# A change to a kernel

A Trainium2 kernel in raw Bass. Each change is traced through the code before it is run; then its result is given, and at the end why.

## The inputs

From the reference program:

~~~python
D_MODEL = 1024
BATCH = 1
SEQ = 1024
DEPTH = 1
HEAD_DIM = 64
D_ATTN = D_MODEL // 2
N_HEADS = D_ATTN // HEAD_DIM
DILATED_GROUPS = ((128, 1), (512, 4), (2048, 16))
N_GROUPS = len(DILATED_GROUPS)
N_QKV = 3 * N_GROUPS * N_HEADS * HEAD_DIM
D_HYENA = D_MODEL // 2
HYENA_ORDER = 2
FILTER_EMB = 33
FILTER_WIDTH = 64
DECAY_TARGET = 1e-2
FAST_DECAY_PCT = 0.3
SLOW_DECAY_PCT = 1.5
N_IN = N_QKV + D_ATTN + 3 * D_HYENA + D_HYENA + 2 * D_MODEL
DEEPNORM_ALPHA = (2 * DEPTH) ** 0.25
DEEPNORM_BETA = (8 * DEPTH) ** -0.25
LN_EPS = 1e-5
D_MIX = D_MODEL
SSM_WIDTH = D_MIX // 2
SSM_GROUP = 16
SSM_GROUPS = SSM_WIDTH // SSM_GROUP
SSM_STATE = 64
MLA_HEADS = 4
QK_NOPE = 128
QK_ROPE = 64
QK_DIM = QK_NOPE + QK_ROPE
V_HEAD = 128
MLA_WIDTH = MLA_HEADS * V_HEAD
Q_LORA = 256
KV_LORA = 128
PLE_DIM = 256
ROPE_THETA = 10000.0
Q_BLOCK = 128
RMS_EPS = 1e-6
DT_MIN = 1e-3
DT_MAX = 1e-1
MAX_POS_OFFSET = 4096
DEEPNORM_ALPHA_2 = (2 * DEPTH) ** 0.25
D_IN = sum(IN_SPLITS)
def setup_inputs(seed=0):
    out = dict(first_inputs(seed))
    for name, value in second_inputs(seed + 1).items():
        if name != "x":
            out[name + "_2"] = value
    return out
def setup_inputs(seed=0):
    import zlib
    import numpy as np
    out = dict(_drawn_inputs(seed))
    spreads = {}
    factors = {'b_ada': 4.304,
     'b_in': 5.459,
     'conv_b': 4.704,
     'filt_bias': 3.695,
     'b_out': 8.0,
     'ln_b': 5.656,
     'ln_emb_b_2': 2.901,
     'a_re_2': 64.0,
     'a_im_2': 64.0,
     'log_dt_2': 64.0,
     'b_re_2': 64.0,
     'b_im_2': 64.0,
     'c_re_2': 64.0,
     'c_im_2': 64.0,
     'w_glu_2': 7.655,
     'b_glu_2': 64.0,
     'q_norm_g_2': 8.0,
     'kv_norm_g_2': 8.0,
     'ln_b_2': 2.841}
    for name, (base, spread) in spreads.items():
        noise = np.random.default_rng([zlib.crc32(name.encode()), seed]).standard_normal(out[name].shape)
        drawn = base * np.exp(spread * noise) if base else spread * noise
        out[name] = __import__('jax').numpy.asarray(drawn.astype(out[name].dtype))
    for name, factor in factors.items():
        out[name] = (out[name] * factor).astype(out[name].dtype)
    return out
~~~

## The kernel

This version passes the check below. Parts that the changes do not touch are left out, as marked.

~~~python
import math
from contextlib import ExitStack
from dataclasses import dataclass
from typing import Callable
import numpy as np
import concourse.bass as bass
from concourse import mybir
fp32 = mybir.dt.float32
fp32r = mybir.dt.float32r
i32 = mybir.dt.int32
ALU = mybir.AluOpType
ACT = mybir.ActivationFunctionType
AX = mybir.AxisListType
P = 128
ARENA = 53200
S = 1024
D = 1024
KT = D // P
NT = S // P
# ... lines 20 to 88 left out
class Kernel:
# ... lines 90 to 94 left out
        self.PS = self.ctx.enter_context(nc.psum_tensor("banks", [P, 8, 512], fp32))
# ... lines 96 to 104 left out
    def at(self, off, *dims):
        assert off + int(np.prod(dims)) <= ARENA, (off, dims)
        return self.shaped(self.A[:, off:off + int(np.prod(dims))], dims)
    def part(self, name, off, *dims):
        n = int(np.prod(dims))
        assert off + n <= ARENA, (off, n)
        t = self.nc.alloc_sbuf_tensor_at(name, [P, n], fp32r, offset=self.base + 4 * off)
        return self.shaped(t[:, :], dims)
# ... lines 113 to 128 left out
def split_product(nc, out, lhs, rhs, start, stop):
    (lh, ll), (rh, rl) = lhs, rhs
    nc.tensor.matmul(out, ll, rh, start=start, stop=False)
    nc.tensor.matmul(out, lh, rl, start=False, stop=False)
    return nc.tensor.matmul(out, lh, rh, start=False, stop=stop)
# ... lines 134 to 136 left out
IDENT = 0
COLS1 = 128
COLS2 = COLS1 + 128
MODT = COLS2 + 64
GATE = MODT + 16
# ... lines 142 to 145 left out
HT = 1408
# ... lines 147 to 154 left out
MERGED, WRING = SLOT[5], SLOT[7]
# ... lines 156 to 161 left out
def reduced_sine_argument(nc, link, out, x, k, quarter=0.0, signal=None):
# ... lines 163 to 174 left out
def front(K):
    nc, io, PS = K.nc, K.io, K.PS
# ... lines 177 to 183 left out
    both = lambda slot, i: K.at(SLOT[slot] + CH * i, 2, CH)
    ident, cols1, cols2, modT, gate = K.at(IDENT, P), K.at(COLS1, N_COLS1), K.at(COLS2, 64), K.at(MODT, 16), K.at(GATE, D)
# ... lines 186 to 197 left out
    rows = K.at(o, 2, P); o += 2 * P
# ... lines 199 to 209 left out
    K.h_parts = [(K.part(f"h{c}_hi", HT_HI + 2 * S * c, 2, S), K.part(f"h{c}_rest", HT + 2 * S * c, 2, S)) for c in range(KT // 2)]
# ... lines 211 to 236 left out
    with ExitStack() as ctx:
# ... lines 238 to 244 left out
        var, std, nmr_ready, norm_a = s("var"), s("std"), s("nmr"), s("norm_a")
# ... lines 246 to 251 left out
        w_hi, w_rest, proj_mm, p_ready, conv_done, t_done, row_ready = s("w_hi"), s("w_rest"), s("proj"), s("p"), s("conv"), s("t"), s("row")
# ... lines 253 to 255 left out
        def _(sp):
# ... lines 257 to 266 left out
            sp.dma_start(ident, io["ident"]).then_inc(row1_in, 16)
# ... lines 268 to 284 left out
            for q in range(4):
                sp.dma_start(gate_bias[32 * q:32 * q + 32, :], bcast_rows(io["b_ada"][0, 2 * D + 256 * q:2 * D + 256 * q + 256], 32)).then_inc(bias_in, 16)
# ... lines 287 to 305 left out
            sp.dma_start(gate, bcast_rows(gate_rows[0])).then_inc(gate_in, 16)
# ... lines 307 to 333 left out
        def _(pool):
# ... lines 335 to 340 left out
            def rest(T):
                hi, lo = w_parts[T % 2]
                pool.wait_ge(w_hi, T + 1)
                nc.gpsimd.tensor_tensor(lo, w_slots[:, T % 2, :], hi.bitcast(fp32), ALU.subtract).then_inc(w_rest, 1)
# ... lines 345 to 358 left out
        def _(pe):
# ... lines 360 to 375 left out
            def filter_rows(stage, n):
# ... lines 377 to 383 left out
                elif n == 0:
                    pe.wait_ge(row_ready, 3)
# ... lines 386 to 427 left out
            def inverse(a, l):
# ... lines 429 to 431 left out
                H = spectrum(a, l)
# ... lines 433 to 448 left out
            def project(T, halves=(0, 1), rows=()):
                rows = dict(rows)
                if 0 in halves:
# ... lines 452 to 458 left out
                    if T >= 2:
                        if T - 2 < X2:
                            pe.wait_ge(row_ready, T - 1)
# ... lines 462 to 482 left out
            nc.tensor.transpose(PS[:, 7, 128:256], rows[:, 1, :], ident).then_inc(rows_tr, 1)
# ... lines 484 to 486 left out
            nc.tensor.transpose(PS[:, 7, 0:128], rows[:, 0, :], ident).then_inc(rows_tr, 1)
# ... lines 488 to 532 left out
        def _(act):
# ... lines 534 to 548 left out
            def modulation_rows(pair):
                act.wait_ge(mod_done, pair + 1)
                dst = mod[:, pair * 256:(pair + 1) * 256] if pair < 2 else gate_row
                nc.scalar.copy(dst, PS[:, 2, 0:256]).then_inc(mod_taken, 1)
            def deviations(h):
                act.wait_ge(var, h + 1)
                nc.scalar.activation(rstd[:, 4 * h:4 * h + 4], mv[:, 4 * h:4 * h + 4, 1], ACT.Sqrt).then_inc(std, 1)
# ... lines 556 to 558 left out
            def take_columns(n):
                act.wait_ge(tr_done, n + 1)
                nc.scalar.copy(hT[:, n % 8, n // 8 * 512:(n // 8 + 1) * 512], PS[:, 4 + n % 3, :]).then_inc(xt_taken, 1)
# ... lines 562 to 568 left out
            def round_h(n):
                h, c = n // 4, n % 4
                half = slice(h * 512, (h + 1) * 512)
# ... lines 572 to 575 left out
                nc.scalar.copy(K.h_parts[c][0][:, :, half], hT[:, 2 * c:2 * c + 2, half]).then_inc(h_hi, 1)
            def take_spectrum(stage, l):
# ... lines 578 to 582 left out
                nc.scalar.copy(K.at(SLOT[1] + 2 * CH * l, 2 * CH), flat(PS[:, 4 + 2 * (l % 2):6 + 2 * (l % 2), :])).then_inc(hs_ready, 1)
            def round_weights(T):
                act.wait_ge(w_in[T % 2], 16 * (T // 2 + 1))
                nc.scalar.copy(w_parts[T % 2][0], w_slots[:, T % 2, :]).then_inc(w_hi, 1)
            def take_rows(T):
# ... lines 588 to 593 left out
                last.then_inc(row_ready, 1)
            def take_projection(T):
# ... lines 596 to 608 left out
                for h in range(2):
                    act.wait_ge(proj_mm, 2 * T + h + 1)
                    half = slice(h * 512, (h + 1) * 512)
# ... lines 612 to 625 left out
            def take_inverse(a, l):
# ... lines 627 to 630 left out
                if a == 0:
                    nc.scalar.copy(dst, src).then_inc(iv_ready, 1)
# ... lines 633 to 650 left out
            act.dma_start(rows[47:63, 1, :], io["b_ada"][:, 0:2 * D].rearrange("o (n p) -> (o n) p", p=P)).then_inc(row1_in, 16)
# ... lines 652 to 704 left out
        def _(dve):
            chain = Count(order)
            def link(ins, signal=None):
                signal = signal or chain
                signal.by(ins)
                dve.wait_ge(signal.sem, signal.n)
# ... lines 711 to 721 left out
            def statistics(i):
                dve.wait_ge(x_in[i // 2], 16)
                nc.vector.bn_stats(stats[:, i, 0:6], xr[i // 4][:, i % 4, 0:512])
                link(nc.vector.bn_stats(stats[:, i, 6:12], xr[i // 4][:, i % 4, 512:1024]))
# ... lines 726 to 729 left out
            def reciprocals(h):
                part = slice(4 * h, 4 * h + 4)
                dve.wait_ge(std, h + 1)
# ... lines 733 to 780 left out
            def multiply(a, l):
                H = spectrum(a, l)
                hr, hi = H[:, 0, :], H[:, 1, :]
# ... lines 784 to 835 left out
            def rest_of_h(n):
                h, c = n // 4, n % 4
                hi, lo = K.h_parts[c]
                half = slice(h * 512, (h + 1) * 512)
                dve.wait_ge(h_hi, n + 1)
                nc.vector.tensor_tensor(lo[:, :, half], hT[:, 2 * c:2 * c + 2, half], hi[:, :, half].bitcast(fp32), ALU.subtract).then_inc(h_rest, 1)
            def rest_of_weights(T):
                dve.wait_ge(w_hi, T + 1)
                hi, lo = w_parts[T]
                nc.vector.tensor_tensor(lo, w_slots[:, T, :], hi.bitcast(fp32), ALU.subtract).then_inc(w_rest, 1)
# ... lines 846 to 915 left out
            dve.wait_ge(row_ready, 4)
# ... lines 917 to 929 left out
            dve.wait_ge(row_ready, 8)
# ... lines 931 to 970 left out
VECS = 1408 + 64
STEPS = VECS + 7 * D
def dilated_attention(K):
    nc, io, PS = K.nc, K.io, K.PS
# ... lines 975 to 1002 left out
    hT, cols1, ident = K.at(HT, KT, S), K.at(COLS1, N_COLS1), K.at(IDENT, P)
# ... lines 1004 to 1039 left out
        rows = [("v", j + 1, n) for n in range(4)] if j + 1 < pairs else []
# ... lines 1041 to 1045 left out
    with ExitStack() as ctx:
# ... lines 1047 to 1059 left out
        def _(sp):
# ... lines 1061 to 1085 left out
            for k in range(KT):
                sp.dma_start(K.at(WOUT + k * D, D), wout[:, k, :]).then_inc(K.wout_in[k], 16)
            for n, v in enumerate((io["b_out"][0], io["ln_g"][0], io["ln_b"][0], io["ln_emb_g_2"], io["ln_emb_b_2"])):
                sp.dma_start(K.at(VECS + n * D, D), bcast_rows(v)).then_inc(K.vec_in, 16)
        @block.gpsimd
        def _(pool):
            def rest(kind, T):
                pool.wait_ge(w_hi, turn(kind, T))
                hi, lo = (w_parts if kind == "w" else wy_parts)[T % 2]
                raw = (w_slots if kind == "w" else wy_slots)[:, T % 2, :]
                nc.gpsimd.tensor_tensor(lo, raw, hi.bitcast(fp32), ALU.subtract).then_inc(w_rest, 1)
# ... lines 1097 to 1242 left out
        def _(act):
            def round_weights(T):
                act.wait_ge(w_in[T % 2], 16 * ((T - TILES - 1) // 2 + 1))
                nc.scalar.copy(w_parts[T % 2][0], w_slots[:, T % 2, :]).then_inc(w_hi, 1)
            def round_branch_weights(m):
# ... lines 1248 to 1250 left out
                nc.scalar.copy(wy_parts[m % 2][0], wy_slots[:, m % 2, :]).then_inc(w_hi, 1)
            def take_projection(n):
# ... lines 1253 to 1265 left out
                func = ACT.Sigmoid if T >= QKV + 9 else ACT.Silu if t == 9 and T < QKV else ACT.Identity
                nc.scalar.activation(dst, src, func, bias=cols1[:, c:c + 1]).then_inc(proj_ready, 1)
            def exponentials(j, u):
# ... lines 1269 to 1271 left out
                st = st_b if strided else st_a
                act.wait_ge(nm_ready, U + 1)
                for h in range(2):
                    last = nc.scalar.activation(sb[:, h, 0:n], sb[:, h, 0:n], ACT.Exp, bias=nm[:, u % 2, h:h + 1], scale=0.125,
                                                accum_out=st[:, i, 2 + h:3 + h])
                last.then_inc(exp_done, 1)
            def take_output(j, q):
                act.wait_ge(pv_done, UNITS * j + 4 * q + 4)
                nc.scalar.copy(oT[:, 1 - q // 2, q % 2 * 512:(q % 2 + 1) * 512], PS[:, 4 + q % 2, :]).then_inc(o_ready, 1)
            round_weights(TILES + 1)
            act.wait_ge(K.yhy_out, 16)
            for j in range(pairs):
# ... lines 1284 to 1302 left out
                if j == 0:
                    act.wait_ge(sel_in, 32)
                    nc.scalar.copy(sel[0:36, :, :], sel_raw[0:36, :, :]).then_inc(sel_ready, 1)
                    act.wait_ge(sel_ready, 1)
                nc.scalar.copy(wrow[0:36, :], flat(PS[0:36, 4:6, :])).then_inc(wrow_hi, 1)
                for n in more[18:20]:
                    take_projection(n)
            def round_branch(raw, parts, c):
                nc.scalar.copy(parts[c][0], raw[c]).then_inc(y_hi, 1)
            def gate(v):
                nc.scalar.activation(v, v, ACT.Sigmoid).then_inc(sig_ready, 1)
# ... lines 1314 to 1323 left out
            gate(merged[:, 0, :])
            gate(merged[:, 1, :])
# ... lines 1326 to 1329 left out
            gate(merged[:, 2, :])
            gate(merged[:, 3, :])
            take_projection(2 * (QKV + 11) + 1)
            round_branch_weights(1)
            for k in range(4, KT):
                gate(merged[:, k, :])
            gate(gates[0])
# ... lines 1337 to 1358 left out
        def _(dve):
            chain = Count(order)
            diff, weighed, outputs = Count(comb_d), Count(wts_ready), Count(y_ready)
            def link(ins, signal=chain):
                signal.by(ins)
                dve.wait_ge(signal.sem, signal.n)
            def take_scores(j, u):
# ... lines 1366 to 1369 left out
                st = st_b if strided else st_a
# ... lines 1371 to 1375 left out
                for h in range(2):
                    nc.vector.tensor_tensor_reduce(out=sb[:, h, 0:n], in0=PS[:, h, 0:n], in1=bias[:, h, col:col + n],
                                                   scale=1.0, scalar=-3e38, op0=ALU.add, op1=ALU.max, accum_out=st[:, i, h:h + 1]).then_inc(s_taken, 1)
# ... lines 1379 to 1381 left out
                nc.vector.tensor_scalar(nm[:, u % 2, :], st[:, i, 0:2], -0.125, None, ALU.mult).then_inc(nm_ready, 1)
# ... lines 1383 to 1447 left out
            def branch_rest(raw, parts, n):
                hi, lo = parts[n % 2]
                dve.wait_ge(y_hi, n + 1)
                nc.vector.tensor_tensor(lo, raw[n % 2], hi.bitcast(fp32), ALU.subtract).then_inc(y_rest, 1)
            branch_rest(yhy_raw, yhy_parts, 0)
            branch_rest(yhy_raw, yhy_parts, 1)
            for m in range(32):
                k, half = m % 16 // 2, slice(m % 2 * 512, (m % 2 + 1) * 512)
# ... lines 1456 to 1459 left out
                out = merged[:, k, half]
                if m < 16:
                    dve.wait_ge(sig_ready, k + 1)
                    nc.vector.tensor_tensor(out, PS[:, m % 4, :], out, ALU.mult).then_inc(merged_ready, 1)
                else:
                    gate = gates[k][:, half]
                    if k:
                        dve.wait_ge(proj_ready, projected(QKV + 8 + k))
                    else:
                        dve.wait_ge(sig_ready, KT + 1)
                    link(nc.vector.tensor_tensor(gate, PS[:, m % 4, :], gate, ALU.mult))
                    dve.wait_ge(merged_ready, m - 15)
                    nc.vector.tensor_tensor(out, out, gate, ALU.add).then_inc(merged_ready, 1)
X2T = 11648
X2R = X2T + 8192
LATW = X2R
LAT = X2R + KT * 448
LATS = LAT + NT * 448
# ... lines 1478 to 1487 stand in the diff
        self.link(nc.vector.reciprocal(st[:, 15:16], st[:, 15:16]))
        self.link(nc.vector.scalar_tensor_tensor(row, row, st[:, 12:13], gamma, ALU.subtract, ALU.mult))
        self.link(nc.vector.scalar_tensor_tensor(row, row, st[:, 15:16], beta, ALU.mult, ALU.add), *([final] if final else []))
TC = 8
NCH = S // TC
S5M, QTAP, S5S = VECS, VECS + 4096, 10688
S5T, S5W, S5TMP, S5U, S5X, S5G, S5B = 28032, 32128, 36224, 38272, 42368, 46464, 50560
EARLY = 28544
def output_and_states(K):
    nc, io, PS = K.nc, K.io, K.PS
    vec = K.at(VECS, 5, D)
    xin = K.at(VECS + 5 * D, 2, D)
    work = K.at(VECS + 7 * D, 2, D)
    stat = K.at(S5T, 16)
    gate, merged, ident, cols2 = K.at(GATE, D), K.at(MERGED, KT, S), K.at(IDENT, P), K.at(COLS2, 64)
    wout = K.at(WOUT, KT, D)
    x2r, x2T = K.at(X2R, NT, D), K.at(X2T, KT, S)
# ... lines 1505 to 1530 left out
    K.x2_rows = nc.dram_tensor("x2_rows", (P, NT * D), fp32, kind="Internal").ap()
    over_c = lambda a: a.unsqueeze(2).to_broadcast([P, 16, 16])
    y_bank = [2, 3, 4, 5, 6, 7, 2, 3]
    with ExitStack() as ctx:
        s = lambda n: K.sem("os_" + n)
        x_in, mm, t_read, x_used, order = [s("x_in0"), s("x_in1")], s("mm"), s("t_read"), s("x_used"), s("order")
        var, std, row_ready, tr, tr_taken = s("var"), s("std"), s("row"), s("tr"), s("tr_taken")
        rows_out, lat_in, lat_mm, lat_ready = s("rows_out"), s("lat_in"), s("lat_mm"), s("lat")
        wxs_in, b_in, c_in, ds_in, aorder = s("wxs_in"), s("b_in"), s("c_in"), s("ds_in"), s("aorder")
        c_tr, c_ready, xs_mm, xs_ready, u_tr, u_ready = s("c_tr"), s("c_ready"), s("xs_mm"), s("xs_ready"), s("u_tr"), s("u_ready")
# ... lines 1541 to 1551 left out
        def _(sp):
# ... lines 1553 to 1556 left out
            def spill(r):
                sp.wait_ge(row_ready, r + 1)
                sp.dma_start(K.x2_rows[:, r * D:(r + 1) * D], x2r[:, r, :]).then_inc(rows_out, 16)
# ... lines 1560 to 1585 left out
        def _(pe):
# ... lines 1587 to 1596 left out
            def to_columns(r):
                pe.wait_ge(row_ready, r + 1)
                for g in range(2):
# ... lines 1600 to 1602 left out
                    for i in range(4):
                        k = 4 * g + i
                        last = nc.tensor.transpose(PS[:, 4 + n % 4, i * P:(i + 1) * P], x2r[:, r, k * P:(k + 1) * P], ident)
# ... lines 1606 to 1628 left out
            for n in range(2):
                for q in range(4):
                    last = nc.tensor.transpose(PS[:, 6 + n, q * P:(q + 1) * P], craw[:, n, q, :], ident)
# ... lines 1632 to 1636 left out
            for n in range(8):
                q, g2 = n // 2, n % 2
                for i in range(4):
                    g = 2 * (4 * q + i) + g2
                    last = nc.tensor.transpose(PS[:, n, i * P:(i + 1) * P], xs[:, g, :, :], ident)
                last.then_inc(u_tr, 1)
            pe.wait_ge(wt_ready, 1)
            for n in range(8):
                pe.wait_ge(u_ready, n + 1)
                q, ri = n // 2, n % 2
                for i in range(4):
                    last = nc.tensor.transpose(PS[:, n, i * P:(i + 1) * P], (WTr, WTi)[ri][:, 4 * q + i, :, :], ident)
                last.then_inc(w_tr, 1)
            pe.wait_ge(kb_ready, 1)
            for n in range(8):
                pe.wait_ge(w_ready, n + 1)
                q, g2 = n // 2, n % 2
                half = slice(64 * g2, 64 * g2 + 64)
                for i in range(4):
                    j = 4 * q + i
                    nc.tensor.matmul(PS[0:16, n, i * P:(i + 1) * P], kB[half, 0, j, :], QR[half, j, 0:8, :], start=True, stop=False)
                    last = nc.tensor.matmul(PS[0:16, n, i * P:(i + 1) * P], kB[half, 1, j, :], QN[half, j, 0:8, :], start=False, stop=True)
                last.then_inc(k_mm, 1)
            for n in range(8):
                pe.wait_ge(k_ready, n + 1)
                q, ri = n // 2, n % 2
                for i in range(4):
                    j = 4 * q + i
                    for g2 in range(2):
                        half = slice(64 * g2, 64 * g2 + 64)
                        last = nc.tensor.matmul(PS[half, n, i * P:(i + 1) * P], W[:, j, ri, half], U[:, g2, j, :], start=True, stop=True)
# ... lines 1668 to 1674 left out
            def outputs(q):
# ... lines 1676 to 1681 left out
                for i in range(4):
# ... lines 1683 to 1685 left out
                    for state, taps in ((G[0], QR), (G[1], QN)):
                        for g2 in range(2):
                            half = slice(64 * g2, 64 * g2 + 64)
                            last = nc.tensor.matmul(out(g2, i), state[half, j, :], taps[half, j, 1:9, :], start=False, stop=(taps is QN))
# ... lines 1690 to 1703 left out
        def _(act):
            def take_columns(r):
                for g in range(2):
                    n = 2 * r + g
                    act.wait_ge(tr, n + 1)
                    nc.scalar.copy(x2T[:, 4 * g:4 * g + 4, r:S:8], PS[:, 4 + n % 4, :].rearrange("p (a b) -> p a b", b=P)).then_inc(tr_taken, 1)
            def deviation(n):
                act.wait_ge(var, n + 1)
                nc.scalar.activation(stat[:, 15:16], stat[:, 14:15], ACT.Sqrt).then_inc(std, 1)
            def take_inputs(t):
                act.wait_ge(xs_mm, t + 1)
                nc.scalar.copy(xs[:, :, t, :], PS[:, t % 6, :].rearrange("p (g c) -> p g c", c=16)).then_inc(xs_ready, 1)
# ... lines 1716 to 1735 left out
            for n in range(8):
# ... lines 1737 to 1739 left out
                nc.scalar.copy(U[:, n % 2, 4 * (n // 2):4 * (n // 2) + 4, :], PS[:, n, :].rearrange("p (a b) -> p a b", b=P)).then_inc(u_ready, 1)
            for n in range(8):
                act.wait_ge(w_tr, n + 1)
                nc.scalar.copy(W[:, 4 * (n // 2):4 * (n // 2) + 4, n % 2, :], PS[:, n, :].rearrange("p (a b) -> p a b", b=P)).then_inc(w_ready, 1)
            for n in range(8):
                act.wait_ge(k_mm, n + 1)
                nc.scalar.copy(Ksb[0:16, n % 2, 4 * (n // 2):4 * (n // 2) + 4, :], PS[0:16, n, :].rearrange("p (a b) -> p a b", b=P)).then_inc(k_ready, 1)
            act.wait_ge(rows_out, 16 * NT)
            for i in range(NT):
# ... lines 1749 to 1753 left out
                nc.scalar.copy(lat[:, i, :], PS[:, i % 2, 0:448]).then_inc(lat_ready, 1)
# ... lines 1755 to 1770 left out
        def _(dve):
            chain = Count(order)
            def link(ins, signal=chain):
                signal.by(ins)
                dve.wait_ge(signal.sem, signal.n)
# ... lines 1776 to 1834 left out
            norm = RowNorm(nc, dve, link, stat, Count(var), std)
# ... lines 1836 to 1845 left out
            for r in range(NT):
                dve.wait_ge(x_in[r % 2], 16 * (r // 2 + 1))
                row = x2r[:, r, :]
# ... lines 1849 to 1940 left out
YG, YGT, YST, GMT, SECW = 28032, 32128, 36224, 40320, 44416
# ... lines 1942 to 1953 left out
def project_second(K, gelu_done, y_ready, lat_ready):
    nc, io, PS = K.nc, K.io, K.PS
    ident, cols2, x2T = K.at(IDENT, P), K.at(COLS2, 64), K.at(X2T, KT, S)
    cqT, ckvT, kr_parts = K.at(CQT, 2, S), K.at(CKVT, S), K.part("key_rope", KRT, S)
    K.kr_parts = kr_parts
# ... lines 1959 to 1967 left out
    sg = K.at(YG, 2, 512)
# ... lines 1969 to 2006 left out
    def remainders(pool):
        for T in range(8):
            pool.wait_ge(w_hi, T + 1)
            hi, lo = w_split[w_at(T)]
            nc.gpsimd.tensor_tensor(lo, w_raw[w_at(T)], hi.bitcast(fp32), ALU.subtract).then_inc(w_rest, 1)
    def products(pe):
# ... lines 2013 to 2038 left out
        nc.tensor.transpose(PS[:, 7, 0:NT], posf[0:NT, :], ident[0:NT, 0:NT]).then_inc(pos_tr, 1)
# ... lines 2040 to 2060 left out
    def round_columns(k):
        nc.scalar.copy(x_parts[k][0], x2T[:, k, :]).then_inc(x_hi, 1)
    def round_weights(act, T):
        act.wait_ge(w_in[T % 2], 16 * (T // 2 + 1))
        nc.scalar.copy(w_split[w_at(T)][0], w_raw[w_at(T)]).then_inc(w_hi, 1)
    def evictions(act):
# ... lines 2067 to 2076 left out
        for n in range(8):
# ... lines 2078 to 2080 left out
            nc.scalar.copy(dst, PS[:, y_tr_bank[n], :].rearrange("p (a b) -> p a b", b=P)).then_inc(y_taken, 1)
# ... lines 2082 to 2088 left out
        nc.scalar.activation(rinv, rinv, ACT.Sqrt).then_inc(rms_ready, 1)
        for n in range(8):
# ... lines 2091 to 2094 left out
            nc.scalar.activation(sg[:, n % 2, :], PS[:, 6 + h, :], ACT.Sigmoid, bias=cols2[:, 32 + c:33 + c]).then_inc(glu_sig, 1)
# ... lines 2096 to 2103 left out
    def rest_of_columns(dve, k):
        hi, lo = x_parts[k]
        dve.wait_ge(x_hi, rounded.index(k) + 1)
        nc.vector.tensor_tensor(lo, x2T[:, k, :], hi.bitcast(fp32), ALU.subtract).then_inc(x_rest, 1)
    def vectors(dve):
        chain = Count(order)
        def link(ins, signal=chain):
            signal.by(ins)
            dve.wait_ge(signal.sem, signal.n)
# ... lines 2113 to 2140 left out
        for n in range(8):
# ... lines 2142 to 2147 left out
            nc.vector.tensor_tensor(d, d, sg[:, n % 2, :], ALU.mult).then_inc(ys_ready, 1)
# ... lines 2149 to 2155 left out
def latent_attention(K):
    nc, io, PS = K.nc, K.io, K.PS
    ident = K.at(IDENT, P)
# ... lines 2159 to 2175 left out
    K.y_raw = [K.at(place, 2, S) for place in (YST, YST + 2 * S, YMT, YMT + 2 * S)]
    K.o_raw = [K.at(X2R + 2 * D * i, 2, D) for i in range(4)]
    K.y_parts = [(K.part(f"so_y{i}_hi", y_places[i], 2, S), K.part(f"so_y{i}_rest", place, 2, S))
                 for i, place in enumerate((YST, YST + 2 * S, YMT, YMT + 2 * S))]
    K.o_parts = [(K.part(f"so_o{i}_hi", X2T + 2 * D * i, 2, D), K.part(f"so_o{i}_rest", X2R + 2 * D * i, 2, D)) for i in range(4)]
# ... lines 2181 to 2202 left out
    def up_parts(h, n):
        hi, lo = (qn, kn, qr)[n // 2][h % 2]
        cols = slice(n % 2 * 512, n % 2 * 512 + 512)
        return hi[:, cols], lo[:, cols]
    with ExitStack() as ctx:
# ... lines 2208 to 2214 left out
        def _(sp):
            sp.dma_start(causal, io["causal"]).then_inc(causal_in, 16)
            w_out = io["w_out_2"][0].rearrange("(k p) n -> p k n", p=P)
            sp.dma_start(K.at(X2R, 3, D), w_out[:, 0:3, :]).then_inc(wout_in, 16)
            sp.dma_start(K.at(X2R + 4 * D, 3, D), w_out[:, 4:7, :]).then_inc(wout_in, 16)
            sp.wait_ge(v_mm, NT)
            sp.dma_start(K.at(X2R + 3 * D, D), w_out[:, 3, :]).then_inc(wout_in, 16)
            sp.wait_ge(t_done, up_job[MLA_HEADS - 1, 3] + 1)
            sp.dma_start(K.at(X2R + 7 * D, D), w_out[:, 7, :]).then_inc(wout_in, 16)
            sp.wait_ge(wout_in, 64)
        @block.gpsimd
        def _(pool):
            for j in range(2):
                nc.gpsimd.memset(qr[j][1][64:128, :].bitcast(fp32), 0.0).then_inc(rest_clear, 1)
            for i in range(2):
                for j, (raw, (hi, lo)) in enumerate(((K.y_raw[i], K.y_parts[i]), (K.o_raw[i], K.o_parts[i]))):
                    pool.wait_ge(mix_hi, 2 * i + j + 1)
                    nc.gpsimd.tensor_tensor(lo, raw, hi.bitcast(fp32), ALU.subtract)
        @block.tensor
        def _(pe):
# ... lines 2235 to 2245 left out
            def scores(u):
# ... lines 2247 to 2253 left out
                rows = slice(i * P, (i + 1) * P)
# ... lines 2255 to 2265 left out
            def project_up(g):
# ... lines 2267 to 2269 left out
                out, cols = PS[:, 4 + g % 2, :], slice(n % 2 * 512, n % 2 * 512 + 512)
# ... lines 2271 to 2275 left out
                else:
                    for i in range(4):
                        row = rope_rows[h // 2][:, 4 * (n % 2) + i, h % 2, :]
                        for half in (slice(0, 64), slice(64, 128)):
                            last = nc.tensor.matmul(PS[half, 4 + g % 2, i * P:(i + 1) * P], row, ident, start=True, stop=True)
                last.then_inc(t_done, 1)
            def transposes(g):
# ... lines 2283 to 2285 left out
                for b in range(b0, b1):
                    src = sb[:, which % 2, b * P:(b + 1) * P] if kind == "p" else orow[:, b, :]
                    last = nc.tensor.transpose(PS[:, 4 + g % 2, (b - b0) * P:(b - b0 + 1) * P], src, ident)
# ... lines 2289 to 2318 left out
        def _(act):
            for i in range(NT):
                act.wait_ge(v_mm, i + 1)
                nc.scalar.copy(vr[:, i, :], PS[:, i % 4, :]).then_inc(v_ready, 1)
            def round_up(g):
                _, h, n, _ = t_jobs[g]
                act.wait_ge(t_done, g + 1)
                nc.scalar.copy(up_parts(h, n)[0], PS[:, 4 + g % 2, :]).then_inc(up_hi, 1)
            for g in range(UPS):
                round_up(g)
            for step in range(len(units) + 2):
# ... lines 2330 to 2349 left out
                if LAST + 1 <= step < LAST + 5:
                    i, j = divmod(step - LAST - 1, 2)
                    raw, (hi, _) = (K.o_raw[i], K.o_parts[i]) if j else (K.y_raw[i], K.y_parts[i])
                    nc.scalar.copy(hi, raw).then_inc(mix_hi, 1)
        @block.vector
        def _(dve):
            chain = Count(order)
            def link(ins, signal=chain):
                signal.by(ins)
                dve.wait_ge(signal.sem, signal.n)
# ... lines 2360 to 2374 left out
            def rest_of_up(g):
                _, h, n, _ = t_jobs[g]
                dve.wait_ge(up_hi, UPS * h + n + 1)
                hi, lo = up_parts(h, n)
                half = slice(0, 64 if n >= 4 else P)
                nc.vector.tensor_tensor(lo[half, :], PS[half, 4 + g % 2, :], hi[half, :].bitcast(fp32), ALU.subtract).then_inc(t_taken, 1)
# ... lines 2381 to 2383 left out
            def take(g, dst, gate=None):
                dve.wait_ge(t_done, g + 1)
                src = PS[:, 4 + g % 2, 0:dst.shape[1]]
                if gate is None:
                    nc.vector.tensor_copy(dst, src).then_inc(t_taken, 1)
                else:
                    nc.vector.tensor_tensor(dst, src, gate, ALU.mult).then_inc(t_taken, 1)
# ... lines 2391 to 2410 left out
                    nc.vector.reciprocal(rl[:, u:u + 1], l[:, u:u + 1]).then_inc(rl_ready, 1)
                if step >= 2 and units[step - 2][1] == NT - 1:
                    h = units[step - 2][0]
                    for n, g in enumerate(range(out_job[h], out_job[h] + 2)):
                        take(g, ymT[:, h, n * 512:(n + 1) * 512], gmT[:, h, n * 512:(n + 1) * 512])
                if next_up(step) is not None:
                    rest_of_up(next_up(step))
def second_output(K):
    nc, io, PS = K.nc, K.io, K.PS
    ident = K.at(IDENT, P)
    x2r = K.at(YG, NT, D)
    y_parts, o_parts = K.y_parts, K.o_parts
    o = GMT + 4 * 2 * S
    places = [o + D * i for i in range(3)] + [VECS + D * i for i in range(4)] + [ROPE]
    assert o + 3 * D <= ARENA and VECS + 4 * D <= YMT and YST + 4 * S <= GMT
# ... lines 2426 to 2432 stand in the diff
    flat = lambda banks: banks.rearrange("p a b -> p (a b)")
# ... lines 2434 to 2441 stand in the diff
        def _(pool):
            for r in range(NT):
                pool.dma_start(x2r[:, r, :], K.x2_rows[:, r * D:(r + 1) * D]).then_inc(row_in[r], 16)
        @block.sync
# ... lines 2446 to 2452 stand in the diff
                sp.dma_start(vec[:, n, :], bcast_rows(io[name][0])).then_inc(vec_in, 16)
            for r in range(NT):
                sp.wait_ge(row_ready, r + 1)
                sp.dma_start(out_class[:, r, :], x2r[:, r, :]).then_inc(K.out_done, 16)
            sp.wait_ge(K.out_done, 16 * NT)
        @block.tensor
        def _(pe):
            def mixed(r, k, h):
                return split_product(nc, PS[:, 2 * (r % 4) + h, :], tuple(v[:, k % 2, r:S:8] for v in y_parts[k // 2]),
                                     tuple(v[:, k % 2, h * 512:(h + 1) * 512] for v in o_parts[k // 2]), k == 0, k == KT - 1)
            for k in range(KT):
                if k >= 4 and k % 2 == 0:
                    pe.wait_ge(rest_ready, k - 2)
                for r in range(4):
                    for h in range(2):
# ... lines 2468 to 2490 stand in the diff
                    pe.wait_ge(sig, r)
# ... lines 2492 to 2518 stand in the diff
                nc.scalar.copy(y_parts[i][0], K.y_raw[i]).then_inc(hi_ready, 1)
                nc.scalar.copy(o_parts[i][0], K.o_raw[i]).then_inc(hi_ready, 1)
# ... lines 2521 to 2545 stand in the diff
            def link(ins, signal=chain):
                signal.by(ins)
                dve.wait_ge(signal.sem, signal.n)
            norm = RowNorm(nc, dve, link, stat, Count(var), std)
            u, used, rows = Count(u_ready), Count(pp_used), Count(row_ready)
            for i in range(2, 4):
# ... lines 2552 to 2574 stand in the diff
                link(nc.vector.tensor_tensor(x2r[:, r, :], x2r[:, r, :], sg[:, r % 2, :], ALU.add))
# ... lines 2576 to 2581 stand in the diff
        steps = [lambda: front(K),
                 lambda: dilated_attention(K),
                 lambda: output_and_states(K),
                 lambda: latent_attention(K),
                 lambda: second_output(K)]
        for step in steps:
            step()
            K.end_phase()
INPUTS = ["x", "c", "w_ada", "b_ada", "w_in", "b_in", "conv_w", "conv_b", "filt_w1", "filt_b1", "filt_w2", "filt_b2",
          "filt_w3", "filt_b3", "filt_w4", "filt_freq", "filt_bias", "w_proj_attn", "w_proj_hyena", "w_out", "b_out",
          "ln_g", "ln_b", "p_2", "positions_2", "ln_emb_g_2", "ln_emb_b_2", "w_in_2", "a_re_2", "a_im_2", "log_dt_2",
          "b_re_2", "b_im_2", "c_re_2", "c_im_2", "d_skip_2", "w_glu_2", "b_glu_2", "q_norm_g_2", "w_uq_2",
          "kv_norm_g_2", "w_ukv_2", "w_out_2", "w_pg_2", "w_pp_2", "ln_g_2", "ln_b_2"]
def kernel(**inputs):
    import concourse.bacc as bacc
    from concourse.bass_utils import run_bass_kernel_spmd as run
# ... lines 2598 to 2603 left out
    io["out"] = nc.dram_tensor("out_x", (1, S, D), fp32, kind="ExternalOutput").ap()
# ... lines 2605 to 2607 left out
~~~

## The check

Each version is built for the chip and then run in the instruction-level simulator with its race detector on. The run must end, and the outputs must be finite and agree with the reference within bounds. A version can fail by a data race, a semaphore race, a deadlock, NaN or inf, wrong values, a read of memory that it has not written, or a refusal by the build. The simulator fills memory that was never written with NaN and refuses most reads of bytes that still belong to an earlier tile.

## Change 1, to the kernel above

~~~diff
--- before.py
+++ after.py
@@ -1478,10 +1478,12 @@
 class RowNorm:
     def __init__(self, nc, dve, link, stat, var_signal, std_sem):
         self.nc, self.dve, self.link, self.stat, self.var, self.std = nc, dve, link, stat, var_signal, std_sem
-    def __call__(self, row, gamma, beta, final=None):
+    def statistics(self, row, h):
+        self.link(self.nc.vector.bn_stats(self.stat[:, 6 * h:6 * h + 6], row[:, 512 * h:512 * h + 512]))
+    def __call__(self, row, gamma, beta, final=None, measured=False):
         nc, st = self.nc, self.stat
-        self.link(nc.vector.bn_stats(st[:, 0:6], row[:, 0:512]))
-        self.link(nc.vector.bn_stats(st[:, 6:12], row[:, 512:1024]))
+        for h in range(0 if measured else 2):
+            self.statistics(row, h)
         self.link(nc.vector.bn_aggr(st[:, 12:14], st[:, 0:12]))
         self.link(nc.vector.tensor_scalar(st[:, 14:15], st[:, 13:14], 1e-5, None, ALU.add), self.var)
         self.dve.wait_ge(self.std, self.var.n)
@@ -2426,7 +2428,9 @@
     wpg = [K.at(place, D) for place in places]
     g_parts = [(K.part(f"so_g{k}_hi", X2T + D * k, D), K.part(f"so_g{k}_rest", place, D)) for k, place in enumerate(places)]
     stat = K.at(ROPE + D, 16)
-    prow, pT, wpp, vec = K.at(X2R, NT, 256), K.at(X2R + 2048, 2, NT, P), K.at(X2R + 4096, 2, D), K.at(X2R + 6144, 2, D)
+    prow, wpp, vec = K.at(X2R, NT, 256), K.at(X2R + 4096, 2, D), K.at(X2R + 6144, 2, D)
+    p_parts = K.part("so_p_hi", X2R + 2048, 2, NT, P), K.part("so_p_rest", GMT + 2 * S, 2, NT, P)
+    wpp_parts = K.part("so_wpp_hi", GMT + 4 * S, 2, D), K.part("so_wpp_rest", X2R + 4096, 2, D)
     u_parts = [(K.part(f"so_u{j}_hi", YST + 2 * D * j, D), K.part(f"so_u{j}_rest", YST + 2 * D * j + D, D)) for j in range(2)]
     sg = K.at(GMT, 2, D)
     out_class = io["out"][0].rearrange("(n r) d -> n r d", r=8)
@@ -2434,8 +2438,9 @@
     with ExitStack() as ctx:
         s = lambda n: K.sem("so_" + n)
         wpp_in, p_in, vec_in, order, hi_ready, rest_ready, g_hi, g_rest = (s(n) for n in ("wpp_in", "p_in", "vec_in", "order", "hi", "rest", "g_hi", "g_rest"))
-        p_tr, p_taken, mix, u_ready, ut, u_hi, u_rest, pg, pp, sig, pp_used, var, std, row_ready = (s(n) for n in (
-            "p_tr", "p_taken", "mix", "u", "ut", "u_hi", "u_rest", "pg", "pp", "sig", "pp_used", "var", "std", "row"))
+        p_tr, mix, u_ready, ut, u_hi, u_rest, pg, pp, sig, pp_used, var, std, row_ready = (s(n) for n in (
+            "p_tr", "mix", "u", "ut", "u_hi", "u_rest", "pg", "pp", "sig", "pp_used", "var", "std", "row"))
+        mix_last, p_hi, p_rest, wpp_hi, wpp_rest = s("mix_last"), s("p_hi"), s("p_rest"), s("wpp_hi"), s("wpp_rest")
         row_in, wpg_in = [s(f"row_in{r}") for r in range(NT)], [s(f"wpg_in{k}") for k in range(KT)]
         block = ctx.enter_context(nc.Block())
         @block.gpsimd
@@ -2446,7 +2451,7 @@
         def _(sp):
             for k in range(KT):
                 sp.dma_start(wpg[k], io["w_pg_2"][0, k * P:(k + 1) * P, :]).then_inc(wpg_in[k], 16)
-            sp.wait_ge(mix, NT)
+            sp.wait_ge(mix_last, KT)
             sp.dma_start(prow, io["p_2"][0, 0].rearrange("(n r) e -> n r e", r=8)).then_inc(p_in, 16)
             sp.dma_start(wpp, io["w_pp_2"][0].rearrange("(k p) n -> p k n", p=P)).then_inc(wpp_in, 16)
             for n, name in enumerate(("ln_g_2", "ln_b_2")):
@@ -2468,23 +2473,52 @@
                         last = mixed(r, k, h)
                     if k == KT - 1:
                         last.then_inc(mix, 1)
-            for r in range(4, NT):
+            for r in range(4, NT - 1):
                 pe.wait_ge(u_ready, r - 3)
                 for h in range(2):
                     for k in range(KT):
                         last = mixed(r, k, h)
                 last.then_inc(mix, 1)
             def to_columns(r):
-                pe.wait_ge(u_ready, 8 if r < 2 else r + 1)
+                pe.wait_ge(u_ready, 5 + r if r < 2 else r + 1)
                 if r >= 2:
                     pe.wait_ge(u_rest, r - 1)
                 for k in range(KT):
                     last = nc.tensor.transpose(PS[:, 2 * (r % 2) + k // 4, k % 4 * P:(k % 4 + 1) * P], x2r[:, r, k * P:(k + 1) * P], ident)
                 last.then_inc(ut, 1)
+            def gate(r, k, h):
+                return split_product(nc, PS[:, 4 + h, :], tuple(v[:, k * P:(k + 1) * P] for v in u_parts[r % 2]),
+                                     tuple(v[:, h * 512:(h + 1) * 512] for v in g_parts[k]), k == 0, k == KT - 1)
+            def side_columns(n):
+                k, h = n // 2, n % 2
+                if n == 0:
+                    pe.wait_ge(p_in, 16)
+                    pe.wait_ge(u_ready, NT)
+                if n >= 2:
+                    pe.wait_ge(p_rest, n - 1)
+                for i in range(4):
+                    last = nc.tensor.transpose(PS[:, 6 + h, i * P:(i + 1) * P], prow[:, 4 * h + i, k * P:(k + 1) * P], ident)
+                last.then_inc(p_tr, 1)
+            def side_product(r):
+                if r == 0:
+                    pe.wait_ge(wpp_rest, 1)
+                    pe.wait_ge(p_rest, 4)
+                else:
+                    pe.wait_ge(pp_used, r)
+                for h in range(2):
+                    for k in range(2):
+                        last = split_product(nc, PS[:, 6 + h, :], tuple(v[:, k, r, :] for v in p_parts),
+                                             tuple(v[:, k, h * 512:(h + 1) * 512] for v in wpp_parts), k == 0, k == 1)
+                last.then_inc(pp, 1)
             to_columns(0)
             to_columns(1)
-            for r in range(NT):
-                if 1 <= r < NT - 1:
+            pe.wait_ge(u_ready, NT - 4)
+            for k in range(KT):
+                for h in range(2):
+                    last = mixed(NT - 1, k, h)
+                last.then_inc(mix_last, 1)
+            for r in range(NT - 1):
+                if r >= 1:
                     to_columns(r + 1)
                 pe.wait_ge(u_rest, r + 1)
                 if r >= 1:
@@ -2492,27 +2526,27 @@
                 for k in range(KT):
                     if r == 0:
                         pe.wait_ge(g_rest, k + 1)
+                    if r == 0 and k == 6:
+                        side_columns(0)
+                        side_columns(1)
+                    if r == 1 and k == 4:
+                        side_product(0)
                     for h in range(2):
-                        last = split_product(nc, PS[:, 4 + h, :], tuple(v[:, k * P:(k + 1) * P] for v in u_parts[r % 2]),
-                                             tuple(v[:, h * 512:(h + 1) * 512] for v in g_parts[k]), k == 0, k == KT - 1)
+                        last = gate(r, k, h)
                 last.then_inc(pg, 1)
                 if r == 0:
-                    pe.wait_ge(p_in, 16)
-                    for n in range(4):
-                        k, h = n // 2, n % 2
-                        if n >= 2:
-                            pe.wait_ge(p_taken, n - 1)
-                        for i in range(4):
-                            last = nc.tensor.transpose(PS[:, 6 + h, i * P:(i + 1) * P], prow[:, 4 * h + i, k * P:(k + 1) * P], ident)
-                        last.then_inc(p_tr, 1)
-                    pe.wait_ge(wpp_in, 16)
-                    pe.wait_ge(p_taken, 4)
+                    side_columns(2)
+                    side_columns(3)
                 else:
-                    pe.wait_ge(pp_used, r)
-                for h in range(2):
-                    for k in range(2):
-                        last = nc.tensor.matmul(PS[:, 6 + h, :], pT[:, k, r, :], wpp[:, k, h * 512:(h + 1) * 512], start=(k == 0), stop=(k == 1))
-                last.then_inc(pp, 1)
+                    side_product(r)
+            pe.wait_ge(u_rest, NT)
+            pe.wait_ge(sig, NT - 1)
+            for h in range(2):
+                for k in range(KT):
+                    last = gate(NT - 1, k, h)
+                last.then_inc(pg, 1)
+                if h == 0:
+                    side_product(NT - 1)
         @block.scalar
         def _(act):
             for i in range(2, 4):
@@ -2521,25 +2555,38 @@
             def round_columns(r):
                 act.wait_ge(ut, r + 1)
                 nc.scalar.copy(u_parts[r % 2][0], flat(PS[:, 2 * (r % 2):2 * (r % 2) + 2, :])).then_inc(u_hi, 1)
-            act.wait_ge(mix, NT)
             for k in range(KT):
-                if k == 1:
-                    round_columns(0)
+                act.wait_ge(mix_last, k + 1)
                 act.wait_ge(wpg_in[k], 16)
                 nc.scalar.copy(g_parts[k][0], wpg[k]).then_inc(g_hi, 1)
-            round_columns(1)
-            for n in range(4):
+                if k in (1, 3):
+                    round_columns(k // 2)
+            def take_side_columns(n):
                 act.wait_ge(p_tr, n + 1)
-                nc.scalar.copy(pT[:, n // 2, 4 * (n % 2):4 * (n % 2) + 4, :], PS[:, 6 + n % 2, :].rearrange("p (a b) -> p a b", b=P)).then_inc(p_taken, 1)
-            for r in range(NT):
+                nc.scalar.copy(p_parts[0][:, n // 2, 4 * (n % 2):4 * (n % 2) + 4, :], PS[:, 6 + n % 2, :].rearrange("p (a b) -> p a b", b=P)).then_inc(p_hi, 1)
+            act.wait_ge(wpp_in, 16)
+            nc.scalar.copy(wpp_parts[0], wpp).then_inc(wpp_hi, 1)
+            take_side_columns(0)
+            take_side_columns(1)
+            for r in range(NT - 1):
                 act.wait_ge(pg, r + 1)
                 if r >= 2:
                     act.wait_ge(pp_used, r - 1)
                 nc.scalar.activation(sg[:, r % 2, :], flat(PS[:, 4:6, :]), ACT.Sigmoid).then_inc(sig, 1)
+                if r == 0:
+                    take_side_columns(2)
+                    take_side_columns(3)
                 if r + 2 < NT:
                     round_columns(r + 2)
                 act.wait_ge(var, r + 1)
                 nc.scalar.activation(stat[:, 15:16], stat[:, 14:15], ACT.Sqrt).then_inc(std, 1)
+            for h in range(2):
+                act.wait_ge(pg, NT + h)
+                if h == 0:
+                    act.wait_ge(pp_used, NT - 2)
+                nc.scalar.activation(sg[:, 1, h * 512:(h + 1) * 512], PS[:, 4 + h, :], ACT.Sigmoid).then_inc(sig, 1)
+            act.wait_ge(var, NT)
+            nc.scalar.activation(stat[:, 15:16], stat[:, 14:15], ACT.Sqrt).then_inc(std, 1)
         @block.vector
         def _(dve):
             chain = Count(order)
@@ -2552,23 +2599,37 @@
                 for j, (raw, (hi, lo)) in enumerate(((K.y_raw[i], y_parts[i]), (K.o_raw[i], o_parts[i]))):
                     dve.wait_ge(hi_ready, 2 * (i - 2) + j + 1)
                     nc.vector.tensor_tensor(lo, raw, hi.bitcast(fp32), ALU.subtract).then_inc(rest_ready, 1)
-            for r in range(NT):
+            def add_rows(r):
                 dve.wait_ge(row_in[r], 16)
-                dve.wait_ge(mix, r + 1)
+                if r < NT - 1:
+                    dve.wait_ge(mix, r + 1)
+                else:
+                    dve.wait_ge(mix_last, KT)
                 link(nc.vector.scalar_tensor_tensor(x2r[:, r, :], x2r[:, r, :], ALPHA, flat(PS[:, 2 * (r % 4):2 * (r % 4) + 2, :]), ALU.mult, ALU.add), u)
             def rest_of_columns(r):
                 hi, lo = u_parts[r % 2]
                 dve.wait_ge(u_hi, r + 1)
                 nc.vector.tensor_tensor(lo, flat(PS[:, 2 * (r % 2):2 * (r % 2) + 2, :]), hi.bitcast(fp32), ALU.subtract).then_inc(u_rest, 1)
+            def rest_of_side_columns(n):
+                hi, lo = (v[:, n // 2, 4 * (n % 2):4 * (n % 2) + 4, :] for v in p_parts)
+                dve.wait_ge(p_hi, n + 1)
+                nc.vector.tensor_tensor(lo, PS[:, 6 + n % 2, :].rearrange("p (a b) -> p a b", b=P), hi.bitcast(fp32), ALU.subtract).then_inc(p_rest, 1)
+            for r in range(NT - 1):
+                add_rows(r)
             for k in range(KT):
-                if k == 1:
-                    rest_of_columns(0)
+                if k == KT - 1:
+                    add_rows(NT - 1)
                 hi, lo = g_parts[k]
                 dve.wait_ge(g_hi, k + 1)
                 nc.vector.tensor_tensor(lo, wpg[k], hi.bitcast(fp32), ALU.subtract).then_inc(g_rest, 1)
-            rest_of_columns(1)
+                if k in (1, 3):
+                    rest_of_columns(k // 2)
+            dve.wait_ge(wpp_hi, 1)
+            nc.vector.tensor_tensor(wpp_parts[1], wpp, wpp_parts[0].bitcast(fp32), ALU.subtract).then_inc(wpp_rest, 1)
+            for n in range(4):
+                rest_of_side_columns(n)
             dve.wait_ge(vec_in, 32)
-            for r in range(NT):
+            for r in range(NT - 1):
                 dve.wait_ge(sig, r + 1)
                 dve.wait_ge(pp, r + 1)
                 link(nc.vector.tensor_tensor(sg[:, r % 2, :], flat(PS[:, 6:8, :]), sg[:, r % 2, :], ALU.mult), used)
@@ -2576,6 +2637,15 @@
                 if r + 2 < NT:
                     rest_of_columns(r + 2)
                 norm(x2r[:, r, :], vec[:, 0, :], vec[:, 1, :], rows)
+            row = x2r[:, NT - 1, :]
+            dve.wait_ge(pp, NT)
+            for h in range(2):
+                half = slice(h * 512, (h + 1) * 512)
+                dve.wait_ge(sig, NT + h)
+                link(nc.vector.tensor_tensor(sg[:, 1, half], PS[:, 6 + h, :], sg[:, 1, half], ALU.mult))
+                link(nc.vector.tensor_tensor(row[:, half], row[:, half], sg[:, 1, half], ALU.add))
+                norm.statistics(row, h)
+            norm(row, vec[:, 0, :], vec[:, 1, :], rows, measured=True)
 def hybrid_kernel(nc, io):
     K = Kernel(nc, io)
     with K.ctx:
~~~

### Trace

1. The hunks in order.
- `RowNorm`: the two `bn_stats` move into `statistics(row, h)`, and `measured=True` skips them.
- Buffers: `pT` goes. `p_parts` (hi X2R+2048, rest GMT+2S) and `wpp_parts` (hi GMT+4S, rest X2R+4096 over `wpp`) arrive.
- Semaphores: `p_taken` goes; `mix_last`, `p_hi`, `p_rest`, `wpp_hi`, `wpp_rest` come.
- SP: waits `mix_last` 8 instead of `mix` 8.
- PE: row 7's mix (banks 6,7) moves after `to_columns(0/1)`; side transposes and products move into the gate loop; the last gate runs by halves.
- ACT: weight rounding follows `mix_last`; `round_columns` at k=1,3; the last sigmoid is in halves.
- DVE: `add_rows(7)` moves to k=7; side remainders are added; the last row is in halves.

2. Addresses. X2R = 11648+8192 = 19840. `prow` is X2R..+2048, `p_hi` +2048..+4096, `wpp` and its rest +4096..+6144, `vec` +6144..+8192, ending at 28032 = YG. `sg` is GMT..+2048, `p_rest` +2048..+4096, `wpp_hi` +4096..+6144 = 46464, below o = 48512, where the first `wpg` place begins. No two new buffers overlap, except the intended in-place `wpp` remainder.

3. Can mixing rows find its banks free? Rows 0 to 3 use banks 0-7. Rows 4,5,6 wait `u_ready` 1,2,3 and use banks 0-5. Row 7 uses banks 6,7 after `pe.wait_ge(u_ready, NT - 4)` = 4, the read of row 3. `to_columns(0)` writes banks 0,1 after `u_ready` 5, the read of row 4's mix; `to_columns(1)` writes banks 2,3 after 6. These are exactly the counts needed.

4. Does ACT overwrite operands of row 7's mix? `g_parts[k][0]` is X2T+D*k, which is the slab `o_parts[k//2][0][:, k%2]`. ACT waits `mix_last` k+1, incremented by the last matmul of that k; matmuls complete in program order, as the Trainium skill's TensorE page states. Rows 0 to 6 were issued before. At k=7 the wait is 8, and the PE loop increments 8 times.

5. `round_columns(0)` at k=1 writes YST..+1024, and DVE writes +1024..+2048 after `u_hi` 1. That is `so_y0_rest`, holding k=0 and 1 (2S long). `mix_last` 2 has been seen, so both are consumed. `round_columns(1)` at k=3 writes YST+2048 on, and DVE +3072: `so_y1_rest`, k=2 and 3, with `mix_last` 4 seen. Both are covered, the second halves through `u_hi`.

6. Who still reads the GMT region? `y_places` is on left-out lines. Any hi part of y is read by `mixed` in this phase. ACT writes `wpp_hi` after `mix_last` 8. DVE writes `p_rest` after `add_rows(7)`, which waits `mix_last` 8. ACT writes `sg` after its own wait of 8. Wherever these parts lie, the writes come after every mix. The SP loads of `prow`, `wpp` and `vec` over the o remainders also wait 8.

7. Gate row 0 writes banks 4,5, last filled by `mixed(6)`. Does anything wait for `u_ready` 7 first? The line is `pe.wait_ge(g_rest, k + 1)`: DVE issues `g_rest` 1 only after `add_rows(6)`, whose `link(..., u)` waits `u_ready` 7. The order is transitive.

8. `side_columns(0)` at r=0, k=6 waits `p_in` 16 and `u_ready` 8. DVE reaches `add_rows(7)` at its k=7, after `g_rest` 7; it needs only `row_in[7]` and `mix_last` 8. There is no cycle. Banks 6,7 are then free. The open groups are in banks 4,5, so a transpose into 6,7 clears no bits of theirs.

9. Side chain by hand. ACT: `g_hi` 8, `wpp_in`, `wpp_hi` 1, `p_tr` 1 and 2 give `p_hi` 1 and 2. DVE: `wpp_rest` 1, `p_rest` 1,2. PE finishes gate 0 (`pg` 1), then `side_columns(2)` waits `p_rest` 1 and (3) waits 2, so bank 6 and bank 7 are each read by both engines before reuse. ACT then does sigmoid 0, takes `p_tr` 3,4; DVE gives `p_rest` 3,4. PE at r=1, k=4 waits `wpp_rest` 1 and `p_rest` 4 and issues `pp` 1. Could PE be stuck before that? It needs `ut` 3's waits (`u_ready` 3, `u_rest` 1), `u_rest` 2 (given at DVE k=3) and `sig` 1 (given before ACT's side copies). All come without `pp`.

10. DVE r=0 takes `sig` 1, `pp` 1, gives `pp_used` 1, then waits `u_hi` 3, which ACT gives after `ut` 3 from PE's r=1 start. ACT waits `var` 1 only after that. PE's `side_product(1)` waits `pp_used` 1. Middle, r=4: `to_columns(5)` waits `u_rest` 4, given by DVE at r=1; the gate waits `u_rest` 5 (DVE r=2) and `sig` 4; `side_product(4)` waits `pp_used` 4 (DVE r=3). At r=6: `to_columns(7)` waits `u_rest` 6 from DVE r=3. Progress continues.

11. `u_parts` reuse: `round_columns(r+2)` follows `pg` r+1, so gate r has finished reading. For row 7 in slot 1, ACT saw `pg` 6, gate 5.

12. Tail. PE waits `u_rest` 8 and `sig` 7, so banks 4,5 have been read. Half 0 gives `pg` 8; `side_product(7)` waits `pp_used` 7, and DVE supplies exactly seven; `pp` 8; half 1 gives `pg` 9. ACT reads bank 4 at `pg` 8 while PE writes bank 5: different banks, so the collision warning on the PSUM page does not apply. `sig` becomes 8 then 9; DVE waits 8 and 9. The last writes of `sg[1]` follow ACT's earlier `var` 6 and 7, which follow DVE's add for row 5.

13. Is `stat` safe? `norm.statistics(row, 0)` writes columns 0:6 and (row,1) 6:12, each after the linked add of its half; `norm(6)` has ended through links. `bn_aggr` reads 0:12 linked. `var` reaches 8, matching `act.wait_ge(var, NT)`, and `rows` reaches 8 for SP.

14. Operands. `p_rest` takes one PSUM and one SBUF input, [P,4,128] on both sides, on DVE. The side matmuls have fp32r on both operands, [P,128] by [P,512], one bank; `start` on the first of six. The values are the same product as before, split in two parts. DVE needs `wpp` landed: it waits `wpp_hi`, after ACT's `wpp_in` 16.

15. Names: a tensor and a semaphore are both called `so_p_hi` (also `so_wpp_hi` and the rests). `K.sem` and the builder's naming are not printed, so that stays a residual doubt. Semaphores grow by four; the total is not visible. No remaining waits use `p_taken`, and `mix` is waited to 7 at most with 7 increments.

16. Weighing: all places closed. The riskiest access is `round_columns(0)` writing over `so_y0_rest` while row 7 is still being mixed; `act.wait_ge(mix_last, k + 1)` closes it. The expected result is a clean run, with the unseen lines as the remaining risk.

Verdict before the run: it passes the check (chance of passing: 87 in 100).

### Result

The version passed the check. It also gave the right result on a Trainium2 chip.

## Why change 1 passed

A near version failed with a data race:

~~~text
PsumBankConflict: PSUM bank conflict (core 0): PE WRITE(banks) and the earlier DVE READ(banks) both use PSUM bank 6, partitions 0-31, and nothing orders them: the earlier instruction is DVE instruction #1694 and engine PE is only synchronized with DVE instructions through #1693.
[cut]
~~~

From that version to this one:

~~~diff
--- before.py
+++ after.py
@@ -2494,4 +2494,5 @@
                 if n == 0:
                     pe.wait_ge(p_in, 16)
+                    pe.wait_ge(u_ready, NT)
                 if n >= 2:
                     pe.wait_ge(p_rest, n - 1)
~~~

The easiest place to break is bank 6 when `side_columns(0)` first writes it. `mixed(NT - 1, k, h)` puts row 7's sums in banks 6 and 7, and DVE reads them in `add_rows(NT - 1)`, which this change moved to its k = 7, after `g_rest` 7.

PE calls `side_columns(0)` at r = 0, k = 6. By then it has only waited `g_rest` 7, which covers DVE's work up to the remainder of weight slab 6. The next DVE instruction is the row 7 read. `pe.wait_ge(u_ready, NT)` holds the transposes until that read has signalled. It cannot deadlock: `add_rows(7)` needs only `row_in[7]` and `mix_last` 8, both independent of the side columns.

The near version lacks exactly that line. Its message fits: PE WRITE against DVE READ of bank 6, DVE instruction #1694, with PE synchronized only through #1693. Likely #1693 is the subtract that gives `g_rest` 7 and #1694 is the `scalar_tensor_tensor` of row 7.

The rule is in the message and on the PSUM page: two engines on the same bank and quadrant need an order between them.

The trace in hindsight. The forecast was right. Step 8 decided it: it named `u_ready` 8, the DVE read at k = 7 and free banks 6,7, which is what the near version's run shows. Step 16 ranked `round_columns(0)` over `so_y0_rest` as riskiest instead; no run tests that.

Two loose claims are false as worded. Step 9 says `sig` 1 is "given before ACT's side copies"; `take_side_columns(0)` and `(1)` come before sigmoid 0, and only 2 and 3 follow it. The deadlock check still holds, since those two need no `pp`. Step 14 says the values are "the same product as before"; `split_product` leaves out the product of the two rests, so the side product is only close to the former one, and the passing check shows it is within the bounds.

The pass settles step 15's doubts over shared names and semaphore count, and step 6's left-out `y_places` for the simulator run.

To carry over. When a change moves a PSUM read later on one engine and lets another engine reuse the bank earlier, count the last increment the writer has waited for and check that it comes from the read itself, from a later compute instruction or drain of that engine, or from an instruction that another engine issued after waiting for one of these, not from the instruction just before the read.
